# A change to a kernel

A Trainium2 kernel in Tile. Each change is traced through the code before it is run; then its result is given, and at the end why.

## The inputs

From the reference program:

~~~python
D_MODEL = 2048
BATCH = 1
SEQ = 512
DEPTH = 1
CTX_LEN = 256
GRID_W = 64
HEAD_DIM = 128
ATT_W = (3 * D_MODEL) // 4
N_Q_HEADS = ATT_W // HEAD_DIM
N_KV_HEADS = 4
Q_PER_KV = N_Q_HEADS // N_KV_HEADS
KV_W = N_KV_HEADS * HEAD_DIM
FNET_W = D_MODEL // 4
N_FNET_GROUPS = 4
FNET_GROUP = FNET_W // N_FNET_GROUPS
ROPE_THETA = 10000.0
ROPE_AXIS_DIM = HEAD_DIM // 2
ROPE_NFREQ = ROPE_AXIS_DIM // 2
Q_BLOCK = 128
EPS = 1e-6
OFF_Q = 0
OFF_K = OFF_Q + ATT_W
OFF_V = OFF_K + KV_W
OFF_ZA = OFF_V + KV_W
OFF_UB = OFF_ZA + ATT_W
OFF_ZB = OFF_UB + FNET_W
OFF_GA = OFF_ZB + FNET_W
OFF_GB = OFF_GA + D_MODEL
IN_W = OFF_GB + D_MODEL
R_ZA = 0
R_UB = OFF_UB - OFF_ZA
R_ZB = OFF_ZB - OFF_ZA
R_GA = OFF_GA - OFF_ZA
R_GB = OFF_GB - OFF_ZA
kernel_name = "hybrid_gqa_fnet_gated_dit_block"
_drawn_inputs = setup_inputs
def setup_inputs(seed: int = 0) -> dict:
    key = jax.random.key(seed)
    ks = jax.random.split(key, 16)
    f32 = jnp.float32
    nrm = lambda k, shape, s: jax.random.normal(k, shape, f32) * s
    return {
        "x": nrm(ks[0], (BATCH, SEQ, D_MODEL), 1.0),
        "c": nrm(ks[1], (BATCH, D_MODEL), 1.0),
        "ctx": nrm(ks[2], (BATCH, CTX_LEN, D_MODEL), 1.0),
        "c_ctx": nrm(ks[3], (D_MODEL,), 1.0),
        "w_ada": nrm(ks[4], (DEPTH, D_MODEL, 3 * D_MODEL), D_MODEL ** -0.5),
        "b_ada": nrm(ks[5], (DEPTH, 3 * D_MODEL), 0.01),
        "norm_g": 1.0 + nrm(ks[6], (DEPTH, D_MODEL), 0.01),
        "w_in": nrm(ks[7], (DEPTH, D_MODEL, IN_W), D_MODEL ** -0.5),
        "q_norm_g": 1.0 + nrm(ks[8], (DEPTH, HEAD_DIM), 0.01),
        "k_norm_g": 1.0 + nrm(ks[9], (DEPTH, HEAD_DIM), 0.01),
        "w_proj_a": nrm(ks[10], (DEPTH, ATT_W, D_MODEL), ATT_W ** -0.5),
        "w_proj_b": nrm(ks[11], (DEPTH, FNET_W, D_MODEL), FNET_W ** -0.5),
        "w_out": nrm(ks[12], (DEPTH, D_MODEL, D_MODEL), D_MODEL ** -0.5),
        "final_g": 1.0 + nrm(ks[13], (D_MODEL,), 0.01),
    }
def setup_inputs(seed=0):
    import zlib
    import numpy as np
    out = dict(_drawn_inputs(seed))
    spreads = {}
    factors = {'ctx': 5.043,
     'b_ada': 8.0,
     'norm_g': 8.0,
     'q_norm_g': 8.0,
     'k_norm_g': 8.0,
     'final_g': 5.567}
    for name, (base, spread) in spreads.items():
        noise = np.random.default_rng([zlib.crc32(name.encode()), seed]).standard_normal(out[name].shape)
        drawn = base * np.exp(spread * noise) if base else spread * noise
        out[name] = __import__('jax').numpy.asarray(drawn.astype(out[name].dtype))
    for name, factor in factors.items():
        out[name] = (out[name] * factor).astype(out[name].dtype)
    return out
~~~

## The kernel

This version passes the check below. Parts that the changes do not touch are left out, as marked.

~~~python
from contextlib import ExitStack
import numpy as np
import concourse.bass as bass
import concourse.tile as tile
from concourse import mybir
from concourse._compat import with_exitstack
from concourse.masks import make_identity
F32 = mybir.dt.float32
F32R = mybir.dt.float32r
ACT = mybir.ActivationFunctionType
ALU = mybir.AluOpType
AX = mybir.AxisListType
PSUM = bass.MemoryType.PSUM
DRAM = bass.MemoryType.DRAM
P = 128
D = 2048
T = 512
C = 256
KK = D // P
HD = 128
NH = 12
NKV = 4
GQ = NH // NKV
NKEY = T + C
KT = NKEY // P
EPS = 1e-6
GRID = 64
THETA = 10000.0
O_Q, O_K, O_V, O_ZA, O_UB, O_ZB, O_GA, O_GB, IN_W = 0, 1536, 2048, 2560, 4096, 4608, 5120, 7168, 9216
START = [O_UB + P * i for i in range(4)] + [O_ZB + P * i for i in range(4)] + [O_Q, O_Q + P]
NS = len(START)
GROUPS = [(0, 1), (1, 1), (2, 2), (4, 4), (8, 4), (12, 4)]
RAW = 4
HL = (3, 1)
FORMS = ("Z5", "S2", "S3", "S4")
CHAIN = ((0, 0), (0, 1), (1, 1), (1, 0))
PRODUCTS = (("P1", "A11", 0, "a"), ("Q5", "Z5", 1, "b"), ("P2", "A12", ((1, 0),), "a"), ("Q6", "S2", 2, "b"),
            ("P7", "S3", ((0, 1), (1, 1)), "c"), ("Q3", "S4", ((1, 1),), "b"), ("Q4", "A22", 3, "c"))
ONE_GROUP = ("P1", "Q5", "P2", "Q6", "P7", "Q3", "Q4")
BY_DVE_GATES, BY_DVE_OUT = (1,), ()
CHUNKS = (0, 2, 1, 3)
BRANCH_A, BRANCH_B = (0, 1, 2, 3, 4, 5), (6, 7)
def between(g, name, pc):
    f = {"P1": "Z5", "P2": "S2", "Q6": "S3", "P7": "S4"}.get(name)
    return [("form", f, pc - 1)] if f and g == 0 and pc in (1, 2) else []
XCH = [(0, 4), (4, 4), (8, 4), (12, 2), (14, 2)]
def start_pieces():
    off, r = 0, []
    for kb, nk in GROUPS:
        per = 8 // nk
        new = [(kb, nk, t, min(per, NS - t)) for t in range(0, NS, per)]
        new += [(kb + i, min(2, nk), -1, 4) for i in range(0, nk, 2)]
        for p in new:
            cols = p[1] * p[3] * P
            r.append((off, cols) + p)
            off += cols * P
    return r
@with_exitstack
def block_kernel(ctx, tc, xT, ctxT, x, c_row, w_ss, w_gate, vecs, qkg, rope, dft_c, dft_s,
                 w_start, w_kv, w_m, w_g, w_pab, w_o, final_g, out):
    nc = tc.nc
    sb = lambda name, bufs=1, side="left": ctx.enter_context(tc.tile_pool(name=name, bufs=bufs, side=side))
    def region(name, side="left", **kw):
        st = ExitStack()
        return st, st.enter_context(tc.tile_pool(name=name, bufs=1, side=side, **kw))
    const = sb("const")
    hm = sb("hm", KK)
    wp = sb("wp")
    bst, bpool = region("bpool", "right")
    q01 = bpool.tile([P, 2, T], F32, name="q01")
    rc = bpool.tile([P, C], F32, name="rc")
    dsc = ctx.enter_context(tc.tile_pool(name="dsc", bufs=1, space=DRAM))
    gs = dsc.tile([KK, P], F32, name="gs")
    yb_d = dsc.tile([2, 4, P, 2, 512], F32, name="yb_d")
    b_d = dsc.tile([2, P, 2, T], F32, name="b_d")
    at_d = dsc.tile([NH // 2, P, 2, T], F32, name="at_d")
    f_d = dsc.tile([4, P, 8, 256], F32, name="f_d")
    g_d = dsc.tile([2, 2, 4, P, 1024], F32, name="g_d")
    pss, ps = region("ps", None, space=PSUM)
    cnt = [0]
    def uid(s):
        cnt[0] += 1
        return f"{s}{cnt[0]}"
    def bank(shape=(P, 512)):
        return ps.tile(list(shape), F32, tag="b1", bufs=4, name=uid("pb"))
    def bank2():
        return ps.tile([P, 1024], F32, tag="b2", bufs=2, name=uid("pd"))
    def split_from(src, hi, lo):
        nc.scalar.activation(hi, src, ACT.Copy)
        nc.vector.tensor_tensor(lo, src, hi.bitcast(F32), op=ALU.subtract)
    todo, ahead = [], []
    chain, left = [], [0] * 4
    raw_pools, hl_pools = [(wp, RAW, "raw", RAW)], [wp] * HL[0]
    class Piece:
        def __init__(self, key, parts, cols, n, kind="wp", stage=None, pc=0, nxt=None, dst=None):
            self.key, self.parts, self.cols, self.n, self.kind = key, parts, cols, n, kind
            self.stage, self.pc, self.nxt, self.dst = stage, pc, nxt, dst
            self.raws, self.out, self.aside = [], None, False
    def stream(key, src, *a, **k):
        todo.append(Piece(key, src if isinstance(src, list) else [src], *a, **k))
    def start_load():
        e = todo[0]
        used = [p for a in ahead for p, _ in a.raws]
        free = [p for p in raw_pools for _ in range(p[1] - used.count(p))]
        if len(e.parts) > len(free) or e.stage == 0 and (not chain or left[e.pc]):
            return False
        todo.pop(0)
        for p, src in zip(free, e.parts):
            raw = p[0].tile([P, 1024], F32, tag=p[2], bufs=p[3], name=uid("wr"))[:, : e.cols]
            nc.sync.dma_start(raw, src)
            e.raws.append((p, raw))
        if e.stage == 0:
            nc.sync.dma_start(chain[e.pc], e.first)
            left[e.pc] = 1
        ahead.append(e)
        return True
    def load_more():
        while todo and len(ahead) < 8 and start_load():
            pass
    def hl_tiles():
        hl_pools.append(hl_pools.pop(0))
        pool = hl_pools[-1]
        return [pool.tile([P, 1024], F32R, tag=t, bufs=hl_pools.count(pool), name=uid("w" + t)) for t in ("hi", "lo")]
    def split_piece(e):
        if e.out is not None or e.kind == "raw":
            return
        raws = [r for _, r in e.raws]
        src = raws.pop(0) if e.stage is None else chain[e.pc]
        for r in raws:
            nc.vector.tensor_tensor(src, src, r, op=ALU.add)
        hi, lo = e.dst() if e.dst else hl_tiles()
        hi, lo = hi[:, : e.cols], lo[:, : e.cols]
        split_from(src, hi, lo)
        if e.nxt is not None:
            nc.gpsimd.dma_start(src, e.nxt, accum_op=ALU.add)
        if e.stage == 3:
            left[e.pc] = 0
        r = lambda t: t.rearrange("p (n m) -> p n m", n=e.n)
        e.out = (r(hi), r(lo))
    def get(key):
        load_more()
        turn = [e for e in ahead if not e.aside]
        assert turn[0].key == key, (turn[0].key, key)
        for e in turn[: len(hl_pools)]:
            split_piece(e)
        load_more()
        e = turn[0]
        ahead.remove(e)
        return e.raws[0][1] if e.kind == "raw" else e.out
    def get_aside(key):
        while not any(e.key == key for e in ahead):
            assert start_load(), key
        e = next(e for e in ahead if e.key == key)
        ahead.remove(e)
        return e.raws[0][1]
    def mm3(o, ah, al, bh, bl, start, stop, cont=False):
        nc.tensor.matmul(o, ah, bh, start=start, stop=False, skip_group_check=cont)
        nc.tensor.matmul(o, ah, bl, start=False, stop=False, skip_group_check=cont)
        nc.tensor.matmul(o, al, bh, start=False, stop=stop, skip_group_check=cont)
    ident = const.tile([P, P], F32, name="ident")
    make_identity(nc, ident)
    ones = const.tile([P, P], F32, name="ones")
    nc.vector.memset(ones, 1.0)
    mhalf = const.tile([P, 16], F32, name="mhalf")
    nc.vector.memset(mhalf, -0.5)
    eps_t = const.tile([P, 1], F32, name="eps_t")
    nc.vector.memset(eps_t, EPS)
    small = const.tile([P, 6 * KK], F32, name="small")
    nc.sync.dma_start(small, vecs)
    cvt, bada, ng = small[:, : 2 * KK], small[:, 2 * KK : 5 * KK], small[:, 5 * KK :]
    bsc1 = const.tile([P, KK], F32, name="bsc1")
    nc.vector.tensor_scalar(bsc1, bada[:, KK : 2 * KK], 1.0, None, op0=ALU.add)
    shift = const.tile([P, KK, 2], F32, name="shift")
    gain = const.tile([P, KK, 2], F32, name="gain")
    gcol = const.tile([P, KK], F32, name="gcol")
    gparts = const.tile([P, 2 * KK], F32, name="gparts")
    pairs = []
    hhi = [None] * KK
    hlo = [None] * KK
    for p in start_pieces():
        stream(("start", p), w_start[p[0] : p[0] + P * p[1]].rearrange("(p c) -> p c", p=P), p[1], p[2 + 1])
    for q in range(2):
        stream(("dfts", q), dft_s[:, q], 1024, 2, "raw")
    stream(("dftc", 0), dft_c, 256, 1, "raw")
    for w, half in ((0, 0), (0, 1), (1, 1)):
        for pc in range(8):
            stream(("kv", w, half, pc), w_kv[w, pc], 1024, 2)
    def stream_m(i):
        for h in range(2):
            stream(("m", i, h), w_m[i, h], 1024, 8)
    stream_m(10)
    fills = []
    for h in range(NH):
        if h + 2 < NH:
            fills.append(h)
        if h + 1 < NH:
            fills.append(11 + h)
    for i in fills:
        stream_m(i)
    tiles = lambda: [slot(fm, (1024,), F32R) for _ in range(2)]
    def stream_product(name, g, w, by_dve):
        what = next(p[2] for p in PRODUCTS if p[0] == name)
        for pc in range(4):
            key = (name, g, pc)
            if isinstance(what, tuple):
                stream(key, [w[a, b, pc] for a, b in what], 1024, 2)
            else:
                part = lambda i: w[CHAIN[i][0], CHAIN[i][1], pc]
                stream(key, [part(what)] if what in by_dve else [], 1024, 2, stage=what, pc=pc,
                       nxt=part(what + 1) if what < 3 and what + 1 not in by_dve else None)
                todo[-1].first = part(0)
            for f in between(g, name, pc):
                stream(f, f_d[FORMS.index(f[1]), :, 4 * f[2] : 4 * f[2] + 4, :].rearrange("p j c -> p (j c)"), 1024, 4,
                       dst=tiles)
    flat = lambda v: v.rearrange("p t c -> p (t c)")
    DONE = {"P2": (0, 0), "P7": (1, 1), "Q3": (0, 1), "Q4": (1, 0)}
    for i in range(2):
        stream(("b", i), flat(b_d[i]), 1024, 2, "raw")
    for j in CHUNKS:
        for pc in BRANCH_B:
            stream(("pab", j, pc), w_pab[j, pc], 1024, 2)
    for g in range(4):
        for name in ONE_GROUP:
            stream_product(name, g, w_g[g], BY_DVE_GATES)
            if g >= 2 and name in DONE:
                half, c = DONE[name]
                stream(("yb", half, 2 * (g % 2) + c), flat(yb_d[half, 2 * (g % 2) + c]), 1024, 2, "raw")
    S = {}
    nq = KK
    for n, j in enumerate(CHUNKS):
        for pc in BRANCH_A:
            if n == 0:
                stream(("src", pc), flat(at_d[pc]), 1024, 2, dst=tiles)
            stream(("pab", j, pc), w_pab[j, pc], 1024, 2)
            if 4 <= 6 * n + pc < 20:
                stream(("gate", nq), w_gate[nq], 1024, 1, "raw")
                nq += 1
    for c in range(2):
        for pc in range(8):
            stream(("o", 2 + c, pc), w_o[1, pc // 4, c, pc % 4], 1024, 2)
        for half in range(2):
            stream(("x", half, 2 + c), flat(x[half, 2 + c]), 1024, 1, "raw")
    for name in ONE_GROUP:
        stream_product(name, 4, w_o[0], BY_DVE_OUT)
        half, c = {"P2": (0, 0), "P7": (1, 1), "Q3": (1, 0)}.get(name, (0, 0))
        if name == "Q3":
            stream(("x", 0, 1), flat(x[0, 1]), 1024, 1, "raw")
            todo.insert(len(todo) - 5, todo.pop())
        if name in ("P2", "P7", "Q3"):
            stream(("x", half, c), flat(x[half, c]), 1024, 1, "raw")
    bbst, bbpool = region("bb", "right")
    bb = bbpool.tile([P, 4, T], F32, name="bb")
    pst, ppool = region("part", "right")
    part = ppool.tile([P, NS - 2, T], F32, name="part")
    vals = ppool.tile([P, 4, T], F32, name="vals")
    pt = lambda i: part[:, i, :] if i < NS - 2 else q01[:, i - NS + 2, :]
    pa, pap = region("pa", "right")
    xt = pap.tile([P, KK, T], F32, name="xt")
    def wada_load(kb, h):
        w = pap.tile([P, 8, 256], F32, tag="wada", bufs=4, name=uid("wa"))
        nc.sync.dma_start(w, w_ss[kb, :, 8 * h : 8 * h + 8, :])
        return w
    for a, n in XCH:
        nc.sync.dma_start(xt[:, a : a + n, :], xT[:, a : a + n, :])
    c2 = pap.tile([P, KK, 32], F32, name="c2")
    nc.vector.memset(c2, 0.0)
    rt = pap.tile([P, 1], F32, name="rt")
    ce = pap.tile([P, 2 * KK], F32, name="ce")
# ... lines 269 to 295 left out
    def make_h(hi, lo, src, rr, kb, j, pool, n):
        tmp = pool.tile([P, n], F32, tag="htmp", bufs=2, name=uid("ht"))
        nc.vector.scalar_tensor_tensor(tmp, src, gain[:, kb, j : j + 1], rr, op0=ALU.mult, op1=ALU.mult)
        nc.scalar.activation(hi, tmp, ACT.Identity, bias=shift[:, kb, j : j + 1])
        nc.vector.scalar_tensor_tensor(lo, tmp, shift[:, kb, j : j + 1], hi.bitcast(F32),
                                       op0=ALU.add, op1=ALU.subtract)
    def matvec(acc, pieces):
        kk = 0
        for w in pieces:
            for k in range(w.shape[1]):
                j = kk % 4
                nc.tensor.matmul(acc[32 * j : 32 * j + 32, :256], c2[:, kk, :], w[:, k, :],
                                 start=kk < 4, stop=kk >= KK - 4)
                kk += 1
    def columns(acc):
        o = pap.tile([P, 256], F32, tag="ada_o", bufs=2, name=uid("ado"))
        nc.vector.tensor_copy(o, acc[:, :256])
        sp = acc[:, 512:768]
        for i in range(2):
            nc.tensor.transpose(sp[:, P * i : P * i + P], o[:, P * i : P * i + P], ident)
        r = pap.tile([P, 2, 2], F32, tag="ada_r", bufs=2, name=uid("adr"))
        nc.vector.tensor_reduce(r, sp.rearrange("p (h g r) -> p h r g", h=2, g=4)[:, :, 0:2, :], axis=AX.X, op=ALU.add)
        return r
    def start_work():
        ends = {kb + nk for kb, nk in GROUPS}
        begins = {kb for kb, nk in GROUPS}
        def keep(dst, acc, first):
            if first:
                nc.scalar.copy(dst, acc)
            else:
                nc.vector.tensor_tensor(dst, acc, dst, op=ALU.add)
# ... lines 327 to 349 left out
    def modulation(kb):
        acc = bank2()
        matvec(acc, [wada.pop((kb, h), None) or wada_load(kb, h) for h in range(2)])
        sp = columns(acc)
        nc.vector.tensor_scalar(shift[:, kb, :], sp[:, 0, :], bada[:, kb : kb + 1], None, op0=ALU.add)
        nc.vector.tensor_scalar(gain[:, kb, :], sp[:, 1, :], bsc1[:, kb : kb + 1], ng[:, kb : kb + 1],
                                op0=ALU.add, op1=ALU.mult)
    rx = pap.tile([P, T], F32, name="rx")
    squares(lambda q: (xt[:, q, :], xt[:, q + 1, :]), T, rx, lambda: hm.tile([P, 2, T], F32, tag="h", name=uid("sq"))[:, 0, :])
# ... lines 359 to 361 left out
    for kb in range(KK):
        if kb:
            modulation(kb)
        if kb % 2 == 0:
            pairs.append([hm.tile([P, 2, T], F32R, tag="h", name=uid(n)) for n in ("hh", "hl")])
# ... lines 367 to 377 left out
    def silu_into(dst, z, tmp_pool):
        e = tmp_pool.tile([P, T], F32, tag="sil", bufs=1, name=uid("e"))
        nc.scalar.activation(e, z, ACT.Exp, scale=-1.0)
        nc.vector.tensor_scalar(e, e, 1.0, None, op0=ALU.add)
        nc.vector.reciprocal(e, e)
        nc.vector.tensor_tensor(dst, z, e, op=ALU.mult)
    def mtile(i, acc):
        for h in range(2):
            wh, wl = get(("m", i, h))
            for k in range(8):
                kk = 8 * h + k
                mm3(acc, wh[:, k, :], wl[:, k, :], hhi[kk], hlo[kk], kk == 0, kk == KK - 1)
                yield
    fn, fnp = region("fn")
    uh = fnp.tile([P, 4, T], F32R, name="uh")
    ul = fnp.tile([P, 4, T], F32R, name="ul")
    fch = fnp.tile([P, 2, 256], F32R, name="fch")
    fsq = fnp.tile([P, 2, 2, 2, T], F32R, name="fsq")
    def halves(g):
        u2 = fnp.tile([P, T], F32, tag="u2", bufs=2, name=uid("u2"))
        nc.vector.tensor_tensor(u2[:, :256], part[:, g, :256], part[:, g, 256:], op=ALU.add)
        nc.vector.tensor_tensor(u2[:, 256:], part[:, g, :256], part[:, g, 256:], op=ALU.subtract)
        split_from(u2, uh[:, g, :], ul[:, g, :])
# ... lines 401 to 403 left out
    raw = get(("dftc", 0))
# ... lines 405 to 407 left out
    AH = {}
    def channels(g):
        ah = fnp.tile([P, 4, 256], F32R, tag="ah", bufs=2, name=uid("ah"))
        al = fnp.tile([P, 4, 256], F32R, tag="al", bufs=2, name=uid("al"))
        for m2 in range(2):
            acc = bank()
            for i in range(2):
                mt = 2 * m2 + i
                s = slice(mt * P, (mt + 1) * P)
                mm3(acc[:, 256 * i : 256 * i + 256], uh[:, g, s], ul[:, g, s], fch[:, 0, :], fch[:, 1, :], True, True)
            split_from(acc.rearrange("p (i n) -> p i n", i=2), ah[:, 2 * m2 : 2 * m2 + 2, :], al[:, 2 * m2 : 2 * m2 + 2, :])
        AH[g] = ah, al
# ... lines 420 to 434 left out
    def ct_load(q):
        ct = crp.tile([P, 2, C], F32, tag="ct", bufs=2, name=uid("ct"))
        nc.sync.dma_start(ct, ctxT[:, q : q + 2, :])
        return ct[:, 0, :], ct[:, 1, :]
    def gate_b(g):
        z = part[:, 4 + g, :]
        e = fnp.tile([P, T], F32, tag="sil", bufs=2, name=uid("e"))
        nc.scalar.activation(e, z, ACT.Sigmoid)
        nc.vector.tensor_tensor(z, z, e, op=ALU.mult)
# ... lines 444 to 450 left out
    squares(ct_load, C, rc, lambda: crp.tile([P, C], F32, tag="sq", bufs=4, name=uid("sq")),
            crp.tile([P, C], F32, name="run"))
# ... lines 453 to 457 left out
    kvh = kvp.tile([P, NKV, 2, NKEY], F32R, name="kvh")
    kvl = kvp.tile([P, NKV, 2, NKEY], F32R, name="kvl")
# ... lines 460 to 465 left out
    hch = cpp.tile([P, KK, C], F32R, name="hch")
    hcl = cpp.tile([P, KK, C], F32R, name="hcl")
    kr, krp = region("kr")
    ropek = krp.tile([P, 2, 4, HD], F32, name="ropek")
    gt = krp.tile([P, 2, HD], F32, name="gt")
# ... lines 471 to 474 left out
    def context_rows(kb):
        ct = cpp.tile([P, 2, C], F32, tag="ct", bufs=2, name=uid("ct"))
        nc.sync.dma_start(ct, ctxT[:, kb : kb + 2, :])
        for i in range(2):
            make_h(hch[:, kb + i, :], hcl[:, kb + i, :], ct[:, i, :], rc, kb + i, 1, cpp, C)
    def head_rstd(src, pool):
        sq = pool.tile([P, 4, HD], F32, tag="sq", bufs=1, name=uid("sq"))
        nc.scalar.activation(sq, src, ACT.Square)
        ss = pool.tile([P, 4], F32, tag="ss", bufs=2, name=uid("ss"))
        nc.vector.tensor_reduce(ss, sq, axis=AX.X, op=ALU.add)
        nc.gpsimd.tensor_scalar(ss, ss, 1.0 / HD, EPS, op0=ALU.mult, op1=ALU.add)
        nc.gpsimd.tensor_tensor(ss, ss, mhalf[:, 0:4], op=ALU.pow)
        return ss
    def key_rows(acc, t):
        rr = head_rstd(acc, krp)
        kn = krp.tile([P, 4, HD], F32, tag="kn", bufs=1, name=uid("kn"))
        if t < 4:
            cosb = ropek[:, 0, t, None, :].broadcast_to([P, 4, HD])
            nc.vector.tensor_tensor(kn, acc, cosb, op=ALU.mult)
            t2 = krp.tile([P, 4, HD], F32, tag="sq", bufs=1, name=uid("t2"))
# ... lines 495 to 504 left out
    def key_turn(kn, t):
        s = slice(t * P, (t + 1) * P)
        tp = bank()
        for h in range(4):
            nc.tensor.transpose(tp[:, h * P : (h + 1) * P], kn[:, h, :], ident)
        split_from(tp.rearrange("p (h d) -> p h d", h=4), kvh[:, :, 0, s], kvl[:, :, 0, s])
# ... lines 511 to 515 left out
        for pc in range(8):
# ... lines 517 to 541 left out
    ats_, atp = region("atp")
    ropeq = atp.tile([P, 2, 4, HD], F32, name="ropeq")
    gq = atp.tile([P, 2, HD], F32, tag="sq", bufs=1, name="gq")
# ... lines 545 to 549 left out
    def silu_of_row(half, row, e):
        nc.gpsimd.dma_start(row, c_row[:, 1024 * half : 1024 * half + 1024].broadcast_to([P, 1024]))
        n = e[0].shape[-1]
        for i, t in enumerate(e):
            r = row[:, n * i : n * i + n]
            nc.scalar.activation(t, r, ACT.Sigmoid)
            nc.vector.tensor_tensor(r, r, t, op=ALU.mult)
        return row
    def gate_piece(q, row, w):
        nc.vector.scalar_tensor_tensor(w, w, 1.0, row, op0=ALU.mult, op1=ALU.mult, accum_out=gparts[:, q : q + 1])
    crow = silu_of_row(0, atp.tile([P, 1024], F32, name="crow"),
                       [atp.tile([P, T], F32, tag="hs", bufs=2, name=uid("cs")) for _ in range(2)])
    later = []
    qs, zs = {}, {}
    def q_first(h, qe):
# ... lines 565 to 569 left out
        qn = atp.tile([P, 4, HD], F32, tag="qn", bufs=1, name=uid("qn"))
        nc.vector.tensor_tensor(qn, v, ropeq[:, 0], op=ALU.mult)
        t2 = atp.tile([P, 4, HD], F32, tag="sq", bufs=1, name=uid("t2"))
# ... lines 573 to 577 left out
    def q_second(h, qn):
        tq = bank()
        for t in range(4):
            nc.tensor.transpose(tq[:, t * P : (t + 1) * P], qn[:, t, :], ident)
        qh = atp.tile([P, T], F32R, tag="qh", bufs=2, name=uid("qh"))
        ql = atp.tile([P, T], F32R, tag="ql", bufs=2, name=uid("ql"))
        split_from(tq, qh, ql)
        qs[h] = qh, ql
    def q_done(h, acc):
        qe = atp.tile([P, T], F32, tag="qn", bufs=1, name=uid("qe"))
        nc.scalar.copy(qe, acc)
        later.append([4, lambda: q_first(h, qe)])
    def z_done(h, acc):
        z = atp.tile([P, T], F32, tag="z", bufs=2, name=uid("z"))
        silu_into(z, acc, atp)
        zs[h] = z
    def pair(tag):
        return ps2.tile([P, 2, 512], F32, tag=tag, bufs=2, name=uid(tag))
    forms = {"A11": [(hhi[j][:, :256], hlo[j][:, :256]) for j in range(8)],
             "A12": [(hhi[j + 8][:, :256], hlo[j + 8][:, :256]) for j in range(8)],
             "A22": [(hhi[j + 8][:, 256:], hlo[j + 8][:, 256:]) for j in range(8)]}
    jobs = []
    def job():
        if jobs:
            jobs.pop(0)()
    class Group:
        def __init__(self, g, forms, new, done, tags, last=None):
            self.g, self.forms, self.new, self.done, self.tags, self.last = g, forms, new, done, tags, last
            self.acc, self.V = {}, None
        def mm(self, a, form, j, t, w, start, stop, cont=False):
            s = slice(t * P, (t + 1) * P)
            ah, al = self.forms[form][j]
            mm3(a[:, t, :], ah[:, s], al[:, s], w[0][:, j % 2, :], w[1][:, j % 2, :],
                start, stop, cont)
        def run(self, name):
            form, which = next((f, c) for n, f, _, c in PRODUCTS if n == name)
            start = which not in self.acc
            if start:
                self.acc[which] = pair(self.tags[which])
            a = self.acc[which]
            if name == "Q4" and self.last:
                return self.finish(a, form)
            for pc in range(4):
                w = get((name, self.g, pc))
                for k in range(2):
                    for t in range(2):
                        self.mm(a, form, 2 * pc + k, t, w, start and pc == 0 and k == 0,
                                pc == 3 and k == 1, cont=not start)
                for key in between(self.g, name, pc):
                    self.forms[key[1]][4 * key[2] : 4 * key[2] + 4] = rows4(*get(key))
                job()
            sub = lambda o, x, y: nc.vector.tensor_tensor(o, x, y, op=ALU.subtract)
            if name == "P1":
                self.X = self.new()
                nc.scalar.copy(self.X, a)
            elif name == "Q5":
                self.Y = self.new()
                nc.scalar.copy(self.Y, a)
            elif name == "P2":
                self.done(0, 0, a, None)
            elif name == "Q6":
                self.V = self.new()
                sub(self.V, a, self.X)
                sub(self.Y, self.V, self.Y)
            elif name == "P7":
                sub(self.V, self.V, a)
                self.done(1, 1, self.V, self.V)
            elif name == "Q3":
                if not self.last:
                    sub(self.X, a, self.X)
                self.done(0, 1, a if self.last else self.X, self.X)
            elif name == "Q4":
                sub(self.Y, a, self.Y)
                self.done(1, 0, self.Y, self.Y)
        def finish(self, a, form):
            w = []
            for t in range(2):
                for j in range(8):
                    if len(w) <= j // 2:
                        w.append(get(("Q4", self.g, j // 2)))
                        job()
                        job()
                    self.mm(a, form, j, t, w[j // 2], False, j == 7, cont=True)
                self.last(self.Y, a, t)
    def gate_done(half, c, v, t):
        t = new_ev() if t is None else t
        g = group.g
        nc.scalar.activation(t, v, ACT.Sigmoid)
        if g >= 2:
            yb = get(("yb", half, 2 * (g % 2) + c))
            nc.vector.tensor_tensor(flat(t), flat(t), yb, op=ALU.mult)
        nc.scalar.dma_start(g_d[g // 2, half, 2 * (g % 2) + c], t.rearrange("p t c -> p (t c)"))
    def filler():
        for i in fills:
            acc = bank()
            yield from mtile(i, acc)
            if i < 10:
                q_done(i + 2, acc)
            else:
                z_done(i - 10, acc)
        bsl = []
        for i in range(2):
            raw = get(("b", i)).rearrange("p (n a c) -> p n a c", n=2, a=2)
            for n in range(2):
                hi, lo = (v[:, :, 256:] for v in pairs[2 * i + n])
                split_from(raw[:, n], hi, lo)
                bsl.append((hi, lo))
        for j in CHUNKS:
            w = [get(("pab", j, pc)) for pc in BRANCH_B]
            for t in range(4):
                acc = bank()
                a, s = t // 2, slice((t % 2) * P, (t % 2) * P + P)
                for k in range(4):
                    hi, lo = bsl[k]
                    mm3(acc, hi[:, a, s], lo[:, a, s], w[k // 2][0][:, k % 2, :], w[k // 2][1][:, k % 2, :], k == 0, k == 3)
                    if k < 3:
                        yield
                y = atp.tile([P, T], F32, tag="hs", bufs=2, name=uid("yb"))
                nc.scalar.copy(y, acc)
                nc.gpsimd.dma_start(yb_d[a, j, :, t % 2, :], y)
                yield
    fl = filler()
    def fill(n):
        for _ in range(n):
            next(fl, None)
            for e in later:
                e[0] -= 1
            while later and later[0][0] <= 0:
                later.pop(0)[1]()
    q_first(0, q01[:, 0, :])
    acc = bank()
    for n, _ in enumerate(mtile(10, acc)):
        pass
    z_done(0, acc)
    fill(4)
    later.pop(0)[1]()
    q_first(1, q01[:, 1, :])
    fill(4)
    later.pop(0)[1]()
    def form_row(j):
        hs = []
        for kb in (j, j + 8):
            t = atp.tile([P, T], F32, tag="hs", bufs=2, name=uid("hs"))
            nc.vector.tensor_tensor(t, hhi[kb].bitcast(F32), hlo[kb].bitcast(F32), op=ALU.add)
            hs.append(t)
        a11, a21, a12, a22 = hs[0][:, :256], hs[0][:, 256:], hs[1][:, :256], hs[1][:, 256:]
        f = atp.tile([P, 4, 256], F32, tag="f4", bufs=1, name=uid("f4"))
        nc.vector.tensor_tensor(f[:, 0, :], a21, a22, op=ALU.subtract)
        nc.vector.tensor_tensor(f[:, 2, :], a11, a21, op=ALU.subtract)
        nc.vector.tensor_tensor(f[:, 1, :], f[:, 2, :], a22, op=ALU.add)
        nc.vector.tensor_tensor(f[:, 3, :], a12, f[:, 1, :], op=ALU.subtract)
        nc.gpsimd.dma_start(f_d[:, :, j, :].rearrange("f p c -> p f c"), f)
    ats, probs, pts = {}, {}, {}
    NSTEP = 4 * NH
    def scores(i):
# ... lines 733 to 737 left out
        for a, b in ((0, 512), (512, 768)):
            mm3(sc[:, a:b], qh[:, s], ql[:, s], kvh[:, g, 0, a:b], kvl[:, g, 0, a:b], True, True)
        mx = atp.tile([P, 4], F32, tag="mx", bufs=2, name=uid("mx"))
        nc.vector.tensor_reduce(mx[:, 0:1], sc[:, :NKEY], axis=AX.X, op=ALU.max, negate=True)
        p = atp.tile([P, NKEY], F32, tag="p", bufs=2, name=uid("p"))
# ... lines 743 to 746 left out
    def turn(i):
        p = probs.pop(i)
        tp = bank2()
        for k in range(KT):
            nc.tensor.transpose(tp[:, k * P : (k + 1) * P], p[:, k * P : (k + 1) * P], ident)
        if i % 2 == 0:
            pts[i // 2] = (atp.tile([P, KT, 256], F32R, tag="pth", bufs=1, name=uid("pth")),
                           atp.tile([P, KT, 256], F32R, tag="ptl", bufs=1, name=uid("ptl")))
        a, b = pts[i // 2]
        c = slice((i % 2) * P, (i % 2) * P + P)
        split_from(tp[:, :NKEY].rearrange("p (k q) -> p k q", k=KT), a[:, :, c], b[:, :, c])
    def values(half):
        h = half // 2
        g = h // GQ
        pth, ptl = pts.pop(half)
        av = bank()
        for k in range(KT):
            s = slice(k * P, (k + 1) * P)
            mm3(av[:, :256], kvh[:, g, 1, s], kvl[:, g, 1, s], pth[:, k, :], ptl[:, k, :], k == 0, k == KT - 1)
        if half % 2 == 0:
            ats[h] = atp.tile([P, T], F32, tag="at", bufs=2, name=uid("at"))
        c = slice(256 * (half % 2), 256 * (half % 2) + 256)
        nc.vector.tensor_tensor(ats[h][:, c], av[:, :256], zs[h][:, c], op=ALU.mult)
        if half % 2 == 1:
            nc.gpsimd.dma_start(at_d[h // 2, :, h % 2, :], ats[h])
    for i in range(NSTEP + 2):
        if i < NSTEP:
            scores(i)
        fill(4)
        if i % 2 == 1 and i >= 3:
            values((i - 3) // 2)
        if 1 <= i <= NSTEP:
            turn(i - 1)
        if i % 5 == 4 and i // 5 < 8:
            form_row(i // 5)
        if i < 3 * KK - 2 and i % 3 == 0:
            todo.insert(0, Piece(("gate", i // 3), [w_gate[i // 3]], 1024, 1, "raw"))
            todo[0].aside = True
        elif i < 3 * KK and i % 3 == 2:
            gate_piece(i // 3, crow, get_aside(("gate", i // 3)))
        fill(4 - i % 2)
    fill(64)
    ats_.close()
    kvs.close()
    bst.close()
    rp = ctx.enter_context(tc.tile_pool(name="rp", bufs=1, reuse_waits="tile"))
    def slot(pool, shape, dt=F32):
        return pool.tile([P] + list(shape), dt, tag="h" if pool is hm else "f", bufs=KK, name=uid("s"))
    chain += [rp.tile([P, 1024], F32, name=f"R{pc}") for pc in range(4)]
    wq = ctx.enter_context(tc.tile_pool(name="wq", bufs=1, reuse_waits="tile"))
    hl_pools += [wq] * HL[1]
    fm = ctx.enter_context(tc.tile_pool(name="fm", bufs=1, reuse_waits="tile"))
    evs, evp = region("evp", "right", reuse_waits="tile")
    raw_pools.append((evp, 2, "raw", 2))
    new_ev = lambda: evp.tile([P, 2, 512], F32, tag="ev", bufs=4, name=uid("ev"))
    rows4 = lambda hi, lo: [(hi[:, j, :], lo[:, j, :]) for j in range(4)]
    def split_form(src, pool):
        hi, lo = slot(pool, (4, 256), F32R), slot(pool, (4, 256), F32R)
        split_from(src, hi, lo)
        return rows4(hi, lo)
    for f in FORMS:
        forms[f] = [None] * 8
    pss.close()
    ps2 = ctx.enter_context(tc.tile_pool(name="ps2", bufs=1, space=PSUM, reuse_waits="tile"))
    for g in range(4):
        group = Group(g, forms, new_ev, gate_done, {"a": "x", "b": "y", "c": "x"})
        for name in ONE_GROUP:
            if g == 3 and name == "Q3":
                raw_pools.pop()
            group.run(name)
    evs.close()
    gs_, gp = region("gp", "right", reuse_waits="tile")
    def load_gate(which, half, j):
        t = gp.tile([P, 2, 512], F32, tag="gb" if which else "ga", bufs=4 if which else 2, name=uid("g"))
        nc.gpsimd.dma_start(t, g_d[which, half, j].rearrange("p (t c) -> p t c", t=2))
        return t
    raws, merged, mf, comb = {}, {}, {n: [None] * 8 for n in ("A11", "A21", "A12", "A22") + FORMS}, {}
    def turn_merged(j, i, tag, pool):
        tp = pair(tag)
        for b in range(2):
            for t in range(4):
                c = slice((2 * i + b) * P, (2 * i + b + 1) * P)
                nc.tensor.transpose(tp[:, b, t * P : (t + 1) * P], merged[j, t // 2][:, t % 2, c], ident)
        if i == 0:
            raws[j] = [slot(pool, (4, 256)) for _ in range(2)]
        for h in range(2):
            nc.scalar.copy(raws[j][h][:, 2 * i : 2 * i + 2, :], tp[:, :, 256 * h : 256 * h + 256])
    def form(name, h):
        pool = hm if name in ("A11", "A21", "S2", "S3", "S4", "Z5") or (name, h) == ("A12", 0) else fm
        (a11, a21), (a12, a22) = raws[h], raws.get(h + 2, (None, None))
        if name in ("Z5", "S2"):
            comb[name, h] = slot(hm, (4, 256))
        if name == "Z5":
            nc.vector.tensor_tensor(comb[name, h], a21, a22, op=ALU.subtract)
            nc.vector.tensor_tensor(a21, a11, a21, op=ALU.subtract)
        elif name == "S2":
            nc.vector.tensor_tensor(comb[name, h], a21, a22, op=ALU.add)
            nc.vector.tensor_tensor(a12, a12, comb[name, h], op=ALU.subtract)
        src = {"A11": a11, "A21": a21, "A12": a12, "A22": a22, "S3": a21, "S4": a12}.get(name)
        mf[name][4 * h : 4 * h + 4] = split_form(comb[name, h] if src is None else src, pool)
    crow = silu_of_row(1, slot(fm, (1024,)), [slot(fm, (1024,))])
    nq = KK
    for n, j in enumerate(CHUNKS):
        gb = [load_gate(1, h, j) for h in range(2)]
        ga = [load_gate(0, h, j) for h in range(2)]
        accs = [pair("yx"[n % 2]) for _ in range(2)]
        if n == 0:
            raw_pools.append((hm, 3, "h", KK))
        elif n == 3:
            raw_pools.pop()
        for pc in BRANCH_A:
            if n == 0:
                S[pc] = get(("src", pc))
            wh, wl = get(("pab", j, pc))
            if 4 <= 6 * n + pc < 20:
                gate_piece(nq, crow, get(("gate", nq)))
                nq += 1
                if nq == 2 * KK:
                    nc.vector.tensor_tensor(gcol, gparts[:, :KK], gparts[:, KK:], op=ALU.add)
                    nc.vector.tensor_tensor(gcol, gcol, bada[:, 2 * KK :], op=ALU.add)
                    nc.gpsimd.dma_start(gs.rearrange("k p -> p k"), gcol)
            sh, sl = S[pc]
            for t in range(4):
                s = slice(t * P, (t + 1) * P)
                for k in range(2):
                    mm3(accs[t // 2][:, t % 2, :], sh[:, k, s], sl[:, k, s], wh[:, k, :], wl[:, k, :],
                        pc == 0 and k == 0, pc == BRANCH_A[-1] and k == 1)
            if pc:
                job()
# ... lines 876 to 879 left out
        for i in range(2):
            jobs.append(lambda j=j, i=i, n=n: turn_merged(j, i, "yx"[n % 2], fm if n == 3 else hm))
        jobs += [[lambda: form("A11", 0), lambda: form("A21", 0)], [lambda: form("A12", 0)],
                 [lambda: form("A11", 1), lambda: form("A21", 1)], []][n]
    o, gates, fgs = {}, {}, {}
    def load_rows(g):
        for l, src in ((gates, gs.rearrange("(o k) p -> o (k p)", o=1)), (fgs, final_g)):
            l[g] = slot(fm, (2, 512))
            nc.scalar.dma_start(l[g], src[:, 1024 * g : 1024 * g + 1024].broadcast_to([P, 1024]))
    row = lambda l, j: l[j // 2][:, j % 2, None, :].broadcast_to([P, 2, 512])
    ssq = const.tile([P, 4, 5], F32, name="ssq")
    nc.vector.memset(ssq, 0.0)
    new_o = lambda: slot(fm, (2, 512))
    def squares_of(v, t, i):
        tmp = slot(fm, (1024,))[:, : v.shape[-1]]
        nc.scalar.activation(tmp, v, ACT.Square, accum_out=ssq[:, t, i : i + 1])
    def finish_chunk(half, j):
        t = o[half, j]
        for i in range(2):
            squares_of(t[:, i, :], 2 * half + i, j)
        nc.vector.tensor_tensor(t, t, row(fgs, j), op=ALU.mult)
    def prepare(t, half, j):
        o[half, j] = t
        nc.vector.tensor_tensor(t, t, row(gates, j), op=ALU.mult)
        nc.vector.tensor_tensor(t, get_x(half, j), t, op=ALU.subtract)
# ... lines 905 to 919 left out
    def get_x(half, j):
        return get(("x", half, j)).rearrange("p (t c) -> p t c", t=2)
    def rms(t):
        r = const.tile([P, 2], F32, tag="r", bufs=4, name=uid("r"))
        nc.vector.tensor_reduce(r[:, 0:1], ssq[:, t, :], axis=AX.X, op=ALU.add)
        nc.scalar.activation(r[:, 1:2], r[:, 0:1], ACT.Sqrt, bias=eps_t[:, 0:1], scale=1.0 / D)
        nc.vector.reciprocal(r[:, 1:2], r[:, 1:2])
        return r[:, 1:2]
    def store(t, j, q=None):
        (q or nc.sync).dma_start(out[t * P : (t + 1) * P, 512 * j : 512 * j + 512], o[t // 2, j][:, t % 2, :])
    def scale_early(t):
        r = rms(t)
        for j in (2, 3, 0, 1):
            v = o[0, j][:, t, :]
            if j == 1:
                nc.vector.scalar_tensor_tensor(v, v, r, fgs[0][:, 1, :], op0=ALU.mult, op1=ALU.mult)
            elif j == 2:
                nc.vector.tensor_scalar(v, v, r, None, op0=ALU.mult)
            else:
                nc.scalar.mul(v, v, r)
            store(t, j)
    def last(Y, a, t):
        while jobs:
            job()
        tok = 2 + t
        tmp = slot(fm, (2, 512))[:, 0, :]
        for lo, i in ((0, 0), (256, 4)):
            c = slice(lo, lo + 256)
            nc.vector.tensor_tensor(tmp[:, c], a[:, t, c], gates[0][:, 0, c], op=ALU.mult)
            nc.vector.tensor_tensor(Y[:, t, c], tmp[:, c], Y[:, t, c], op=ALU.add)
# ... lines 950 to 959 left out
        store(tok, 0)
    jobs.insert(0, lambda: form("A22", 0))
    jobs += [lambda: load_rows(1), lambda: form("A12", 1), lambda: form("A22", 1)]
    for c in range(2):
        accs = [pair("yx"[c]) for _ in range(2)]
        for pc in range(8):
            wh, wl = get(("o", 2 + c, pc))
            for t in range(4):
                s = slice((t % 2) * P, (t % 2) * P + P)
                for k in range(2):
                    j = 2 * pc + k
                    ah, al = mf["A%d%d" % (t // 2 + 1, j // 8 + 1)][j % 8]
                    mm3(accs[t // 2][:, t % 2, :], ah[:, s], al[:, s], wh[:, k, :], wl[:, k, :], j == 0, j == KK - 1)
            job()
            if (c, pc) == (0, 2):
                gs_.close()
                opst, op = region("op", "right", reuse_waits="tile")
                raw_pools.append((op, 2, "raw", 2))
            if c == 1 and pc == 4:
                jobs += [lambda: form("Z5", 0), lambda: form("Z5", 1), lambda: load_rows(0)]
        for half in range(2):
            out_done(half, 2 + c, accs[half], None)
    last_group = Group(4, mf, new_o, out_done, {"a": "y", "b": "x", "c": "y"}, last)
    for name in ONE_GROUP:
        if name == "Q5":
            jobs += [lambda: form("S2", 0), lambda: form("S2", 1)]
        elif name == "P2":
            jobs += [lambda: form("S3", 0), lambda: form("S3", 1)]
        elif name == "Q6":
            jobs += [lambda: form("S4", 0), lambda: form("S4", 1)]
        elif name == "Q3":
            prepare(last_group.X, 0, 1)
        elif name == "Q4":
            prepare(last_group.Y, 1, 0)
        last_group.run(name)
# ... lines 995 to 997 left out
def _constants():
# ... lines 999 to 1011 left out
    dft_s = np.stack([np.cos(a), np.sin(a)]).reshape(2, 2, P, T).transpose(2, 0, 1, 3).reshape(P, 2, 2 * T).astype(np.float32)
    return np.ascontiguousarray(rope), np.ascontiguousarray(dft_c), np.ascontiguousarray(dft_s)
def _layout(x, c, ctx, c_ctx, w_ada, b_ada, norm_g, w_in, q_norm_g, k_norm_g, w_proj_a, w_proj_b, w_out, final_g):
    A = lambda v: np.ascontiguousarray(v)
    x, ctx, w_ada, w_in = (np.asarray(v)[0] for v in (x, ctx, w_ada, w_in))
    w_pa, w_pb, w_o = (np.asarray(v)[0] for v in (w_proj_a, w_proj_b, w_out))
    col = lambda v: np.asarray(v).reshape(KK, P).T
# ... lines 1019 to 1035 left out
    cols = lambda kb, nk, o, n: w3[kb : kb + nk, :, o : o + n].transpose(1, 0, 2)
# ... lines 1037 to 1044 left out
    def chunks(w):
        w = w.reshape(8, 2, P, -1, 512).transpose(3, 0, 2, 1, 4)
        return w.reshape(w.shape[0], 8, P, 1024)
# ... lines 1048 to 1054 left out
def kernel(**inputs):
    import concourse.bacc as bacc
    from concourse.bass_utils import run_bass_kernel_spmd
    arrays = _layout(**inputs)
    nc = bacc.Bacc("TRN2", target_bir_lowering=False, num_devices=1, dynamic_dma_scratch_size=4096)
    aps = {k: nc.dram_tensor(f"in_{k}", v.shape, mybir.dt.from_np(v.dtype), kind="ExternalInput").ap()
           for k, v in arrays.items()}
    out = nc.dram_tensor("out_y", (T, D), F32, kind="ExternalOutput").ap()
    with tile.TileContext(nc) as tc:
        block_kernel(tc, **aps, out=out)
    r = run_bass_kernel_spmd(nc, [{f"in_{k}": v for k, v in arrays.items()}], core_ids=[0])
    return r.results[0]["out_y"].reshape(1, T, D)
~~~

## The check

Each version is built for the chip and then run in the instruction-level simulator with its race detector on. The run must end, and the outputs must be finite and agree with the reference within bounds. A version can fail by a data race, a semaphore race, a deadlock, NaN or inf, wrong values, a read of memory that it has not written, or a refusal by the build. The simulator fills memory that was never written with NaN and refuses most reads of bytes that still belong to an earlier tile. Tile gives a tile its slot at its first write; tiles of one tag take their slots in the order in which the code first writes them, while other ready work may be reordered; a deadlock over slots is found when the kernel is built. The race detector takes semaphore waits and drains, with what follows from them, as order. Queue order serves between TensorE's matmuls and transposes, except in the row-tile case below; on another engine it does not order a compute instruction's write after an earlier compute instruction's read, whatever the distance. It also counts as data races, when nothing orders them, two engines on one PSUM bank and 32-partition quadrant, reads included; two matmuls from different row tiles of one tiling mode into one bank and quadrant; and two Pool instructions in which different Q7 cores both read or both write the same 16 partitions, the cores being counted from each operand's start partition. A wait on an engine's compute instruction covers its earlier compute instructions. Most reads of SBUF or PSUM bytes last written under another tensor's name are refused, padding included.

## Change 1, to the kernel above

~~~diff
--- before.py
+++ after.py
@@ -31,7 +31,7 @@
 NS = len(START)
 GROUPS = [(0, 1), (1, 1), (2, 2), (4, 4), (8, 4), (12, 4)]
 RAW = 4
-HL = (3, 1)
+HL, MORE_HL = 3, 2
 FORMS = ("Z5", "S2", "S3", "S4")
 CHAIN = ((0, 0), (0, 1), (1, 1), (1, 0))
 PRODUCTS = (("P1", "A11", 0, "a"), ("Q5", "Z5", 1, "b"), ("P2", "A12", ((1, 0),), "a"), ("Q6", "S2", 2, "b"),
@@ -42,7 +42,7 @@
 BRANCH_A, BRANCH_B = (0, 1, 2, 3, 4, 5), (6, 7)
 def between(g, name, pc):
     f = {"P1": "Z5", "P2": "S2", "Q6": "S3", "P7": "S4"}.get(name)
-    return [("form", f, pc - 1)] if f and g == 0 and pc in (1, 2) else []
+    return [(f, pc - 1)] if f and g == 0 and pc in (1, 2) else []
 XCH = [(0, 4), (4, 4), (8, 4), (12, 2), (14, 2)]
 def start_pieces():
     off, r = 0, []
@@ -90,7 +90,7 @@
         nc.vector.tensor_tensor(lo, src, hi.bitcast(F32), op=ALU.subtract)
     todo, ahead = [], []
     chain, left = [], [0] * 4
-    raw_pools, hl_pools = [(wp, RAW, "raw", RAW)], [wp] * HL[0]
+    raw_pools, hl_pools = [(wp, RAW, "raw", RAW)], [wp] * HL
     class Piece:
         def __init__(self, key, parts, cols, n, kind="wp", stage=None, pc=0, nxt=None, dst=None):
             self.key, self.parts, self.cols, self.n, self.kind = key, parts, cols, n, kind
@@ -117,9 +117,16 @@
     def load_more():
         while todo and len(ahead) < 8 and start_load():
             pass
+    class Halves:
+        def __init__(self, parts):
+            self.parts = parts
+        def __getitem__(self, i):
+            return self.parts[i[1]]
     def hl_tiles():
         hl_pools.append(hl_pools.pop(0))
         pool = hl_pools[-1]
+        if isinstance(pool, int):
+            return [Halves([pairs[2 * pool + k][i][:, :, 256:] for k in range(2)]) for i in range(2)]
         return [pool.tile([P, 1024], F32R, tag=t, bufs=hl_pools.count(pool), name=uid("w" + t)) for t in ("hi", "lo")]
     def split_piece(e):
         if e.out is not None or e.kind == "raw":
@@ -129,13 +136,17 @@
         for r in raws:
             nc.vector.tensor_tensor(src, src, r, op=ALU.add)
         hi, lo = e.dst() if e.dst else hl_tiles()
-        hi, lo = hi[:, : e.cols], lo[:, : e.cols]
-        split_from(src, hi, lo)
+        if isinstance(hi, Halves):
+            for k in range(2):
+                split_from(src[:, 512 * k : 512 * k + 512].rearrange("p (a c) -> p a c", a=2), hi.parts[k], lo.parts[k])
+        else:
+            hi, lo = hi[:, : e.cols], lo[:, : e.cols]
+            split_from(src, hi, lo)
         if e.nxt is not None:
             nc.gpsimd.dma_start(src, e.nxt, accum_op=ALU.add)
         if e.stage == 3:
             left[e.pc] = 0
-        r = lambda t: t.rearrange("p (n m) -> p n m", n=e.n)
+        r = lambda t: t if isinstance(t, Halves) else t.rearrange("p (n m) -> p n m", n=e.n)
         e.out = (r(hi), r(lo))
     def get(key):
         load_more()
@@ -209,9 +220,6 @@
                 stream(key, [part(what)] if what in by_dve else [], 1024, 2, stage=what, pc=pc,
                        nxt=part(what + 1) if what < 3 and what + 1 not in by_dve else None)
                 todo[-1].first = part(0)
-            for f in between(g, name, pc):
-                stream(f, f_d[FORMS.index(f[1]), :, 4 * f[2] : 4 * f[2] + 4, :].rearrange("p j c -> p (j c)"), 1024, 4,
-                       dst=tiles)
     flat = lambda v: v.rearrange("p t c -> p (t c)")
     DONE = {"P2": (0, 0), "P7": (1, 1), "Q3": (0, 1), "Q4": (1, 0)}
     for i in range(2):
@@ -234,6 +242,7 @@
             stream(("pab", j, pc), w_pab[j, pc], 1024, 2)
             if 4 <= 6 * n + pc < 20:
                 stream(("gate", nq), w_gate[nq], 1024, 1, "raw")
+                todo[-1].aside = True
                 nq += 1
     for c in range(2):
         for pc in range(8):
@@ -623,8 +632,8 @@
                     for t in range(2):
                         self.mm(a, form, 2 * pc + k, t, w, start and pc == 0 and k == 0,
                                 pc == 3 and k == 1, cont=not start)
-                for key in between(self.g, name, pc):
-                    self.forms[key[1]][4 * key[2] : 4 * key[2] + 4] = rows4(*get(key))
+                for f, h in between(self.g, name, pc):
+                    self.forms[f][4 * h : 4 * h + 4] = split_form(whole.pop((f, h)), fm)
                 job()
             sub = lambda o, x, y: nc.vector.tensor_tensor(o, x, y, op=ALU.subtract)
             if name == "P1":
@@ -692,10 +701,11 @@
                     mm3(acc, hi[:, a, s], lo[:, a, s], w[k // 2][0][:, k % 2, :], w[k // 2][1][:, k % 2, :], k == 0, k == 3)
                     if k < 3:
                         yield
-                y = atp.tile([P, T], F32, tag="hs", bufs=2, name=uid("yb"))
+                y = new_yb()
                 nc.scalar.copy(y, acc)
                 nc.gpsimd.dma_start(yb_d[a, j, :, t % 2, :], y)
                 yield
+    new_yb = lambda: atp.tile([P, T], F32, tag="hs", bufs=2, name=uid("yb"))
     fl = filler()
     def fill(n):
         for _ in range(n):
@@ -785,7 +795,6 @@
         elif i < 3 * KK and i % 3 == 2:
             gate_piece(i // 3, crow, get_aside(("gate", i // 3)))
         fill(4 - i % 2)
-    fill(64)
     ats_.close()
     kvs.close()
     bst.close()
@@ -793,26 +802,34 @@
     def slot(pool, shape, dt=F32):
         return pool.tile([P] + list(shape), dt, tag="h" if pool is hm else "f", bufs=KK, name=uid("s"))
     chain += [rp.tile([P, 1024], F32, name=f"R{pc}") for pc in range(4)]
-    wq = ctx.enter_context(tc.tile_pool(name="wq", bufs=1, reuse_waits="tile"))
-    hl_pools += [wq] * HL[1]
+    raw_pools.append((rp, 2, "raw", 2))
     fm = ctx.enter_context(tc.tile_pool(name="fm", bufs=1, reuse_waits="tile"))
     evs, evp = region("evp", "right", reuse_waits="tile")
     raw_pools.append((evp, 2, "raw", 2))
     new_ev = lambda: evp.tile([P, 2, 512], F32, tag="ev", bufs=4, name=uid("ev"))
+    new_yb = lambda: new_ev()[:, 0, :]
     rows4 = lambda hi, lo: [(hi[:, j, :], lo[:, j, :]) for j in range(4)]
     def split_form(src, pool):
         hi, lo = slot(pool, (4, 256), F32R), slot(pool, (4, 256), F32R)
         split_from(src, hi, lo)
         return rows4(hi, lo)
-    for f in FORMS:
+    whole = {}
+    for i, f in enumerate(FORMS):
         forms[f] = [None] * 8
+        for h in range(2):
+            whole[f, h] = slot(fm, (4, 256)) if (i, h) < (3, 1) else new_ev().rearrange("p t (j c) -> p (t j) c", j=2)
+            nc.gpsimd.dma_start(whole[f, h], f_d[i, :, 4 * h : 4 * h + 4, :])
+    fill(64)
     pss.close()
     ps2 = ctx.enter_context(tc.tile_pool(name="ps2", bufs=1, space=PSUM, reuse_waits="tile"))
     for g in range(4):
         group = Group(g, forms, new_ev, gate_done, {"a": "x", "b": "y", "c": "x"})
         for name in ONE_GROUP:
-            if g == 3 and name == "Q3":
+            if (g, name) == (0, "Q5"):
+                hl_pools += range(MORE_HL)
+            elif (g, name) == (3, "Q3"):
                 raw_pools.pop()
+                hl_pools[:] = [p for p in hl_pools if not isinstance(p, int)]
             group.run(name)
     evs.close()
     gs_, gp = region("gp", "right", reuse_waits="tile")
@@ -858,8 +875,8 @@
             if n == 0:
                 S[pc] = get(("src", pc))
             wh, wl = get(("pab", j, pc))
-            if 4 <= 6 * n + pc < 20:
-                gate_piece(nq, crow, get(("gate", nq)))
+            if 5 <= 6 * n + pc < 21:
+                gate_piece(nq, crow, get_aside(("gate", nq)))
                 nq += 1
                 if nq == 2 * KK:
                     nc.vector.tensor_tensor(gcol, gparts[:, :KK], gparts[:, KK:], op=ALU.add)
~~~

### Trace

1. Hunks in order.
 - `HL, MORE_HL = 3, 2` replaces the tuple.
 - `between` returns `(f, pc - 1)`.
 - `hl_pools` starts as `[wp] * 3`.
 - `Halves` and an integer entry in `hl_tiles` put a weight piece into `pairs[..][:, :, 256:]`. `split_piece` writes such a piece in two parts.
 - The form pieces leave the stream.
 - The late gate pieces become `aside`.
 - `run` calls `split_form(whole.pop((f, h)), fm)`.
 - The filler takes `new_yb()`, and `fill(64)` moves below the pool closings.
 - `wq` goes, and `rp` gains tag "raw" with 2 bufs.
 - `whole` is loaded from `f_d` into seven `fm` slots and one `ev` slot.
 - Integers join `hl_pools` at (0, Q5) and leave at (3, Q3).
 - The late gate is consumed one index later, by `get_aside`.

2. Space. `wq` held hi and lo of 1024 F32R, 8 KiB a partition. `rp` "raw" adds 2 x 4 KiB. The net growth on the left side is zero, and the `ev` and `fm` tags keep their bufs.

3. Does the stream still match the gets? The form keys are gone from both `stream_product` and `run`. `between` yields (Z5,0), (Z5,1) in P1, then S2 in P2, S3 in Q6 and S4 in P7, only for g = 0. These are eight keys, and `whole` has eight. Each form is complete before its consumer: Z5 before Q5, S2 before Q6, S3 before P7, S4 before Q3.

4. `fm` slots, 16 of tag "f". Before P1, seven wholes are live: `(i, h) < (3, 1)` excludes only (3,1). Half n+1 needs two more slots on top of 7 + n, and then frees its whole. For n = 0 that is 9, for n = 3 it is 12, for n = 6 it is 15. For n = 7 the wholes in `fm` are all gone, so it is 14 + 2 = 16. The count fits exactly, with no cycle.

5. `ev` slots, 4. S4's second half holds one until P7. P1 takes X, Q5 takes Y, and P2 takes the temporary in `gate_done`. Q6's V is the fifth, and waits for the temporary's store to `g_d`, which depends on nothing later. The view `"p t (j c) -> p (t j) c"` gives [128, 4, 256], the shape that `split_form` needs. The yb tiles before that rotate through the other three slots and end in stores.

6. Does the moved `fill(64)` touch a closed pool? The fills list has 10 + 11 = 21 entries, 336 yields, and branch B has 16 banks x 4 = 64, 400 in all. The calls before the close number 8 + 50 x 4 + 25 x 4 + 25 x 3 = 383. So the generator stands at yield 47 of branch B, past every `q_done` and `z_done`. What remains uses `bsl` in `hm`, `wp`, `ps` and `new_yb`. The closure reads the rebound name, so `evp` serves and not the closed `atp`. `ps` closes after the 400 are used up.

7. Are the bytes of the integer slots free? `pairs[0..3][:, :, 256:]` held `bsl`, read last in `fill(64)`. A11 reads only columns `:256` of rows 0 to 7, while A12 and A22 lie in rows 8 to 15. `form_row` ran by i = 39. The integers are added at (0, Q5), after all these reads have been traced, so the write after read is a tracked dependency on the same tiles.

8. Shapes. Part k takes source columns 512k to 512k+511 as [128, 2, 256], and `w[0][:, j % 2, :]` becomes `parts[j % 2]`. The moving operand has 512 elements in two runs of 256, against an output of 512 in one bank. Partition stepping stays in dim 0, which suits the Trainium skill's SBUF page on operand partitions. All pieces of g = 0 to 3 in the window have n = 2 and 1024 columns. Whether the builder minds [2, 256] against [512] is not printed; the element counts agree.

9. The switch at Q5. P1's last get had split Q5 pieces 0 and 1. The next get widens to five and writes Q5 3 and P2 0 into `wp` slots still held by Q5 0 and 1. Q5 0's matmuls need neither, so the splits merely come later. The next pieces take integers 0 and 1. In the steady state piece k+4 takes the slot of k-1, whose matmuls are already traced.

10. The switch at (3, Q3). Before it, the get of the yb piece has split Q3 0 to 3 at most, and `src` is far behind. The filter leaves three `wp` entries. `raw_pools` is [wp, rp, evp], so `pop()` still removes `evp` before `evs.close()`. Pieces in integer slots are read in Q3; later "h" tiles wait for those reads.

11. Gates. Gate 16 is streamed after pab index 4 and taken at index 5, after `get` of that pab, which stands behind it in load order. So `get_aside` finds it loaded. The last is streamed after 19 and taken at 20 (n = 3, pc = 2), when `nq` reaches 32 and `gcol` is summed. Its tile is counted in `used` until it is removed, so no raw pool is overbooked. `load_rows` follows the loop.

12. `finish`, with three hi/lo slots where there were four. It keeps `w[0..3]`, and t = 1 reads `w[0]` again. Q4 3 needs the slot of Q4 0, whose last readers are the t = 1 matmuls of j = 0 and 1. In code order these stand behind the t = 0 matmuls of j = 6 and 7, which read Q4 3. Is it a cycle? Only if the matmuls must keep that order. The t = 1 matmuls write `a[:, 1, :]`, another bank than `a[:, 0, :]`, and depend on neither j = 6, 7 of t = 0 nor on `last(Y, a, 0)`, which reads `a[:, t, c]` of bank 0. They are ready once Q4 0 is split. Scheduling takes ready work past a blocked instruction, so they may run first, free the slot, and let Q4 3 in. No second tile of the tag waits in between, as Q4 3 is the last piece split. The left-out part of `last` comes after its bank-0 reads and gives no data to these matmuls.

13. Chain tiles. P1 and Q5 of one pc can both stand in a window of five; splits go in stream order, and the accumulate DMA of `nxt` follows the split's reads as a tracked dependency. `left[pc]` clears at stage 3 before the next stage 0 load.

14. Weighing. The slot, shape and order counts close. The riskiest new access is the write of weights into `pairs[..][:, :, 256:]`, closed by `hl_pools += range(MORE_HL)` standing after `fill(64)` and by A11 using `[:, :256]`. The remaining doubt is step 12, a build deadlock if TensorE work were not moved forward; the independent banks speak against it. A pass is forecast.

Verdict before the run: it passes the check (chance of passing: 69 in 100).

### Result

The version deadlocked.

~~~text
DeadlockException: Deadlock detected!
Tile whi1783_10953 (needed by I-10955, InstActivation from kernel.py::89) is waiting for a slot of tag 'hi' of pool 'wp' (bufs=3); all of that tag's slots are held by whi1772_10890, whi1779_10938, whi1781_10943.
If the tiles on a line above must be live at the same time, raise bufs= for their tag or give some of them another tag.
  line 1080, in kernel: with tile.TileContext(nc) as tc:
~~~

## Trying a fix

Step 12 found this fault: the refused `whi1783` is the `hi` of Q4 3, and `whi1772`, `whi1779` and `whi1781` are Q4 0, 1 and 2, filling `bufs=3`. The early t = 1 matmuls it relied on did not free Q4 0. Q4 3 needs separate storage; the drained `rp` "raw" slots have it.

~~~diff
--- before.py
+++ after.py
@@ -258,4 +258,5 @@
         if name in ("P2", "P7", "Q3"):
             stream(("x", half, c), flat(x[half, c]), 1024, 1, "raw")
+    todo[-1].dst = lambda: [rp.tile([P, 1024], F32R, tag="raw", bufs=2, name=uid("wl")) for _ in range(2)]
     bbst, bbpool = region("bb", "right")
     bb = bbpool.tile([P, 4, T], F32, name="bb")
~~~

Q4 0 to 2 keep the three `wp` slots, and Q4 3 takes two `rp` slots of the same 4 KiB size, so space does not grow. The last raw load, x (1, 0), is taken before Q4 3 is split, and earlier raw readers are all traced, so nothing circular remains. The main risk is a race or wrong values that the build failure hid, chiefly in the `pairs` slots. A pass is likelier than not. Chance of passing: 83 in 100.

The patched version passed the check.

The run confirms that storage for Q4 3 outside the `wp` tag lets the build finish and the check pass; the patched version was not run on a chip. It cures the fault. It gives up the two `rp` "raw" buffers for loads from that split on, when no load is left, and keeps the change whole. Moving the t loop of `finish` inside its j loop would be another place to mend, by code order; it was not run.

## Why change 1 failed

The deciding rule comes from `finish`: t = 1 reads `w[0]` to `w[3]` again, so in code order all four pieces are live together and need four pairs of tiles. The independent banks did not get the t = 1 matmuls run first. Before the change, `hl_pools += [wq] * HL[1]` supplied the fourth pair.

On a chip. The build stops while the instructions are being ordered, so no program exists and nothing reaches a chip.

The trace in hindsight. Step 12 went wrong. It found the exact shortage, "Q4 3 needs the slot of Q4 0", and then dismissed it with "Scheduling takes ready work past a blocked instruction, so they may run first". Independent banks show only that the t = 1 matmuls could be ready. The step treated that as a promise that the scheduler would rescue an order in which the code itself holds four pieces with three slots.

Step 2 counted the removal of `wq` as bytes and did not ask who needed the slot. Step 14 then ranked the integer slots as the riskiest access and called this a remaining doubt. The patched version passed with the integer slots untouched.

The recounts in steps 4, 6 and 9 stand.

To carry over. When a change removes a buffer from a rotating tag, find any loop that keeps several of its tiles for a second pass, and count them in code order against the slots left. Do not close a shortage on the scheduler's freedom to reorder unless nothing holds the reads that free the slot behind the waiting write.
